# A change to a kernel

A Trainium2 kernel in Tile. Each change is traced through the code before it is run; then its result is given, and at the end why.

## The inputs

From the reference program:

~~~python
D_MODEL = 1024
BATCH = 1
SEQ = 1024
DEPTH = 1
DEC_BATCH = 8
DEC_SEQ = 8
PAST_LEN = 4096
PAGE_SIZE = 128
HEAD_DIM = 64
CONV_WIDTH = 3
A_WIDTH = D_MODEL // 4
B_HEADS = (3 * D_MODEL // 8) // HEAD_DIM
C_Q_HEADS = (3 * D_MODEL // 8) // HEAD_DIM
C_KV_HEADS = C_Q_HEADS // 3
B_WIDTH = B_HEADS * HEAD_DIM
C_WIDTH = C_Q_HEADS * HEAD_DIM
C_KV_WIDTH = C_KV_HEADS * HEAD_DIM
MIX_WIDTH = A_WIDTH + B_WIDTH + C_WIDTH
IN_WIDTH = 3 * A_WIDTH + 3 * B_WIDTH + C_WIDTH + 2 * C_KV_WIDTH
DILATIONS = ((128, 1), (512, 4), (2048, 16))
B_WINDOW_MAX = 2048
C_WINDOW = 128
BLOCK = 128
D_FF = -(-8 * D_MODEL // (3 * 256)) * 256
EPS = 1e-6
ATTN_SCALE = HEAD_DIM ** -0.5
kernel_name = "hybrid_conv_dilated_swa_decoder_step"
_drawn_inputs = setup_inputs
def setup_inputs(seed: int = 0) -> dict:
    key = jax.random.key(seed)
    ks = iter(jax.random.split(key, 32))
    nrm = lambda shape, scale=1.0: jax.random.normal(next(ks), shape, jnp.float32) * scale
    wb = min(B_WINDOW_MAX, PAST_LEN)
    wc = min(C_WINDOW, PAST_LEN)
    return {
        "x_prompt": nrm((BATCH, SEQ, D_MODEL)),
        "x_sample": nrm((DEC_BATCH, DEC_SEQ, D_MODEL)),
        "state_conv": nrm((DEPTH, DEC_BATCH, CONV_WIDTH - 1, A_WIDTH)),
        "cache_b_k": nrm((DEPTH, DEC_BATCH, wb, B_HEADS, HEAD_DIM)),
        "cache_b_v": nrm((DEPTH, DEC_BATCH, wb, B_HEADS, HEAD_DIM)),
        "cache_c_k": nrm((DEPTH, DEC_BATCH, wc, C_KV_HEADS, HEAD_DIM)),
        "cache_c_v": nrm((DEPTH, DEC_BATCH, wc, C_KV_HEADS, HEAD_DIM)),
        "c_prompt": nrm((BATCH, D_MODEL)),
        "c_sample": nrm((DEC_BATCH, D_MODEL)),
        "w_mod": nrm((DEPTH, D_MODEL, 6 * D_MODEL), 0.5 * D_MODEL ** -0.5),
        "b_mod": nrm((DEPTH, 6 * D_MODEL), 0.02),
        "norm_mix": 1.0 + nrm((DEPTH, D_MODEL), 0.02),
        "norm_ffn": 1.0 + nrm((DEPTH, D_MODEL), 0.02),
        "w_in": nrm((DEPTH, D_MODEL, IN_WIDTH), D_MODEL ** -0.5),
        "conv_w": nrm((DEPTH, CONV_WIDTH, A_WIDTH), CONV_WIDTH ** -0.5),
        "sinks": nrm((DEPTH, C_Q_HEADS)),
        "w_out": nrm((DEPTH, MIX_WIDTH, D_MODEL), MIX_WIDTH ** -0.5),
        "w_gate_up": nrm((DEPTH, D_MODEL, 2 * D_FF), D_MODEL ** -0.5),
        "w_down": nrm((DEPTH, D_FF, D_MODEL), D_FF ** -0.5),
        "norm_final": 1.0 + nrm((D_MODEL,), 0.02),
    }
def setup_inputs(seed=0):
    import zlib
    import numpy as np
    out = dict(_drawn_inputs(seed))
    spreads = {}
    factors = {'norm_ffn': 8.0, 'sinks': 8.0, 'norm_final': 2.833}
    for name, (base, spread) in spreads.items():
        noise = np.random.default_rng([zlib.crc32(name.encode()), seed]).standard_normal(out[name].shape)
        drawn = base * np.exp(spread * noise) if base else spread * noise
        out[name] = __import__('jax').numpy.asarray(drawn.astype(out[name].dtype))
    for name, factor in factors.items():
        out[name] = (out[name] * factor).astype(out[name].dtype)
    return out
~~~

## The kernel

This version passes the check below. Parts that the changes do not touch are left out, as marked.

~~~python
from contextlib import ExitStack
import numpy as np
import concourse.bass as bass
import concourse.tile as tile
from concourse import mybir
F32 = mybir.dt.float32
F32R = mybir.dt.float32r
AF = mybir.ActivationFunctionType
OP = mybir.AluOpType
PSUM = bass.MemoryType.PSUM
D = 1024
KC = 8
SEQ = 1024
NS = 64
T = SEQ + NS
DB = 8
DS = 8
WB = 2048
MRAW = 16
ORDER0 = "x0 m0 w0 x1 x2 m1 x3 x4 m2 w1 x5 x6 m3 x7 w2 m4 m5 m6 m7".split()
EARLY = 3
SHB = "toto"
SQ_AFTER = ((0,), (1,), (2,), (3,), (4,), (5,), (6,), (7,))
RSTD_AFTER = 7
RSTD_P = 0
RAWB = 5
SPB = 4
HRAW = 7
SMB = 2
PTB = 1
MODN = (1, 1, 2, 0, 1, 1, 0, 1, 1, 2, 2, 2)
MOD2 = 0
NPRE = 2
UB = 1
NEARLY = 1
SILU = True
FADD = ("gggggggg", "gggggggg", "vvvvvvvv")
FPOOL = ((1, 3, 5, 7), (1, 3, 5, 7), (2, 5, 7))
NADD = tuple("gggggggg")
NSUB = tuple("gggggggg")
NPRI = 0
MERGE = (0,) * 16
# ... lines 43 to 45 left out
DFF = 2816
NFF = DFF // 128
EPS = 1e-6
BIG = 1.0e30
GRP = ((0, 366), (366, 366), (732, 356))
NB = 10
CONV_C = ((), (), ())
CONV_B = ((), (), (0, 1))
FF_GROUPS = ((0, 4), (20, 2), (4, 4), (8, 4), (12, 4), (16, 4))
def build(nc, tc, d):
    st = tc.tile_pool
    with st(name="const", bufs=1) as cst, st(name="rows", bufs=1) as rows, \
            st(name="act", bufs=1) as actp, st(name="stream", bufs=1) as stream, \
            st(name="psum", bufs=1, space=PSUM) as psum:
        _build(nc, tc, d, cst, rows, actp, stream, psum)
def _build(nc, tc, d, cst, rows, actp, stream, psum):
    V, S, G, PE, SP = nc.vector, nc.scalar, nc.gpsimd, nc.tensor, nc.sync
    state = {"n": 0, "copies": [], "sub": SUB1, "nb": 0}
    start = ExitStack()
    stp = start.enter_context(tc.tile_pool(name="start", bufs=1))
    def ps_tile(tag):
        bufs = {"g": 3, "s": 2, "t": 2, "o": 1}[tag]
        return psum.tile([128, 512], F32, tag=tag, bufs=bufs, name="ps_" + tag)
    def row(name):
        return rows.tile([128, T], F32, tag="row", bufs=10, name=name)
    def act_tile():
        return actp.tile([128, 2, KC, 366], F32R, tag="act", bufs=3, name="act")
    def halves(raw, cols, pool, tag, bufs, sub, sp=None):
        if sp is None:
            sp = pool.tile([128, 2, 512], F32R, tag=tag, bufs=bufs, name=tag)
        S.activation(sp[:, 0, :cols], raw[:, :cols], AF.Copy)
        sub.tensor_tensor(sp[:, 1, :cols], raw[:, :cols], sp[:, 0, :cols].bitcast(F32), op=OP.subtract)
        return sp
    def load(src, cols=512, pool=None, tag="wraw", bufs=RAWB):
        raw = (pool or stream).tile([128, 512], F32, tag=tag, bufs=bufs, name=tag)
        SP.dma_start(raw[:, :cols], src)
        return raw
    def split(src, sp=None):
        state["n"] += 1
        return halves(load(src), 512, stream, "wsp", SPB, G if state["n"] % state["sub"] == 0 else V, sp)
    def next_copy(after):
        if state["copies"]:
            with tc.issue_after(after.ins):
                dst, src = state["copies"].pop(0)
                S.dma_start(dst, src)
# ... lines 91 to 102 left out
    cT = stp.tile([128, KC, 9], F32, name="cT")
    S.dma_start(cT, d["cT"])
    sel = cst.tile([128, 9], F32, name="sel")
    S.dma_start(sel, d["sel"])
    ident = cst.tile([128, 128], F32, name="ident")
# ... lines 108 to 110 left out
    def mod_load(t, pool, bufs, tag="mraw"):
        mraw[t] = [load(d["wmod"][t, q], 512, pool, tag, bufs) for q in range(4)]
    biasT = cst.tile([128, 48], F32, name="biasT")
    G.dma_start(biasT, d["bT"])
    gT = cst.tile([128, 24], F32, name="gT")
    G.dma_start(gT, d["gT"])
    convw = cst.tile([128, 2, 3], F32, name="convw")
    G.dma_start(convw, d["convw"])
    sinkB = cst.tile([128, 6], F32, name="sinkB")
    G.dma_start(sinkB, d["sinkB"])
    sinkS = cst.tile([128, 3], F32, name="sinkS")
    G.dma_start(sinkS, d["sinkS"])
    ones = cst.tile([128, 1], F32, name="ones")
# ... lines 124 to 128 left out
    MOD = cst.tile([128, 48, 9], F32, name="MOD")
    csil = cst.tile([128, KC, 32], F32, name="csil")
    V.memset(csil, 0.0)
    S.activation(csil[:, :, 0:9], cT, AF.Silu)
    smp = {}
    for n in ("kc", "vc", "qc0", "qc1", "qc2", "k0", "q0", "v0", "k1", "q1", "v1", "k2", "q2", "v2"):
        smp[n] = cst.tile([128, NS], F32, name="smp_" + n)
    mixS = cst.tile([128, 8, NS], F32, name="mixS")
    mixs = [mixS[:, i, :] for i in range(8)]
    def bc(ap):
        return ap.to_broadcast([128, DB, DS])
    def bi(ap):
        return ap.rearrange("p (b i) -> p b i", b=DB)
    def modb(blk):
        return MOD[:, blk, 1:9][:, :, None].to_broadcast([128, DB, DS])
    MOD_TILES = [(8 + 2 * k, 9 + 2 * k) for k in range(4)] + [(2 * k, 1 + 2 * k) for k in range(4)] + \
                [(16 + 2 * k, 17 + 2 * k) for k in range(4)] + \
                [(24 + k, 32 + k) for k in range(8)] + [(40 + 2 * k, 41 + 2 * k) for k in range(4)]
    def mod_tile(t, bank="g"):
        ps = ps_tile(bank)
        raws = mraw.pop(t)
        first = None
        for k in range(2):
            for q in (3, 2, 1, 0):
                with tc.issue_after(first.ins) if first is not None else ExitStack():
                    ins = PE.matmul(ps[32 * q:32 * q + 32, :256], lhsT=csil[:, 2 * q + k, :],
                                    rhs=raws[q][:, k * 256:k * 256 + 256], start=(k == 0), stop=(k == 1))
                first = first or ins
        mod_out(t, ps, 128, ps)
    def mod_out(t, ps, m, ps2):
        ev = cst.tile([128, 256], F32, tag="modev", bufs=1, name="modev")
# ... lines 160 to 163 left out
        for j, blk in enumerate(MOD_TILES[t]):
# ... lines 165 to 169 left out
            else:
                V.tensor_scalar(MOD[:, blk, :], ps2[:, 256 + j * 16:265 + j * 16], biasT[:, blk:blk + 1], None,
                                op0=OP.add)
    def mm3(ps, sp, kcs, a, n, koff=0, first=True, last=True, acol=None):
        m = len(kcs)
        for j, (wk, ak) in enumerate(kcs):
            w_hi, w_lo = sp(0, wk), sp(1, wk)
            PE.matmul(ps[:, :n], lhsT=w_hi, rhs=a(0, ak), start=first and j == 0, stop=False)
            PE.matmul(ps[:, :n], lhsT=w_hi, rhs=a(1, ak), start=False, stop=False)
            PE.matmul(ps[:, :n], lhsT=w_lo, rhs=a(0, ak), start=False, stop=last and j == m - 1)
    def wsel(sp):
        w = sp.rearrange("p h (k c) -> p h k c", c=128)
        return lambda h, k: w[:, h, k, :]
    def asel(acts, g):
        n = GRP[g][1] + (state["nb"] if acts is h and g == 2 else 0)
        return n, lambda h, k: acts[g][:, h, k, :n]
    def gemm(src, acts, gs, evac):
        pss = {g: ps_tile("g") for g in gs}
        for hf in range(2):
            w = src(hf) if callable(src) else split(src[hf])
            for g in gs:
                n, a = asel(acts, g)
                mm3(pss[g], wsel(w), [(k, hf * 4 + k) for k in range(4)], a, n, first=(hf == 0), last=(hf == 1))
                if hf:
                    ins = evac(pss[g], g)
        return ins
    def inv_rms(pool, sums, n):
        v = pool.tile([128, n], F32, tag="ir_v", bufs=2, name="ir_v")
        y = pool.tile([128, n], F32, tag="ir_y", bufs=2, name="ir_y")
        t = pool.tile([128, n], F32, tag="ir_t", bufs=2, name="ir_t")
        V.tensor_scalar(v, sums, 1.0 / D, EPS, op0=OP.mult, op1=OP.add)
        S.activation(y, v, AF.Sqrt)
        V.reciprocal(y, y)
        V.tensor_mul(t, y, y)
        V.tensor_mul(t, t, v)
        V.tensor_scalar(t, t, -0.5, 1.5, op0=OP.mult, op1=OP.add)
        V.tensor_mul(y, y, t)
        return y
    h = [act_tile() for _ in range(3)]
    wraw = {}
    def early_split(b, i):
        state["n"] += 1
        raw = wraw[b, i] = load(d["w_in"][b, i], 512, stp, "eraw", 2 * EARLY)
        return halves(raw, 512, stream, "wsp", SPB, G if state["n"] % state["sub"] == 0 else V)
# ... lines 214 to 223 left out
    acc = stp.tile([128, 1152], F32, name="acc0")
    G.memset(acc[:, T:], 1.0)
    gps = [[ps_tile("g") for _ in range(3)], [ps_tile("s"), ps_tile("s"), ps_tile("t")]]
    def square(k):
        if k == 0:
            S.activation(acc[:, :T], xr[0], AF.Square)
        else:
            sq = row("sq")
            S.activation(sq, xr[k], AF.Square)
            V.tensor_add(acc[:, :T], acc[:, :T], sq)
    def first_rstd():
# ... lines 235 to 237 left out
        rr = inv_rms(stp, pss[:, :9], 9)
        rrow = row("rrow")
        for g in range(3):
            ps = ps_tile("o")
# ... lines 242 to 248 left out
    for k in range(KC):
# ... lines 250 to 252 left out
        ts = stp.tile([128, NS], F32, tag="tsx", bufs=2, name="tsx")
        V.tensor_tensor(bi(ts), bi(r[:, SEQ:]), modb(8 + k), op=OP.mult)
        for g, (c0, n) in enumerate(GRP):
# ... lines 256 to 271 left out
    def bias_tile():
        return cst.tile([128, 9], F32, tag="bias", bufs=4, name="bias")
    def evac_norm(ps, g, r, s, b, scale=None):
        c0, n = GRP[g]
        m = min(n, SEQ - c0)
        if g == 2:
            if state["nb"]:
                S.activation(b, ps[:, n:n + 9], AF.Copy, scale=scale or 1.0)
            if scale:
                V.scalar_tensor_tensor(s, ps[:, m:n], scale, rrow[:, SEQ:], op0=OP.mult, op1=OP.mult)
            else:
                V.tensor_tensor(s, ps[:, m:n], rrow[:, SEQ:], op=OP.mult)
        return V.tensor_tensor(r[:, c0:c0 + m], ps[:, :m], rrow[:, c0:c0 + m], op=OP.mult)
    def bias_s(b):
        return b[:, 1:9][:, :, None].to_broadcast([128, DB, DS])
    def evac_plain(ps, g, r, s, b, scale=None):
        c0, n = GRP[g]
        m = min(n, SEQ - c0)
        evac_norm(ps, g, r, s, b, scale)
        return add_bias(g, r, s, b, scale)
    def add_bias(g, r, s, b, scale):
        c0, n = GRP[g]
        m = min(n, SEQ - c0)
        ins = S.activation(r[:, c0:c0 + m], r[:, c0:c0 + m], AF.Identity, bias=b[:, 0:1], scale=scale or 1.0)
        if g == 2:
            V.tensor_tensor(bi(s), bi(s), bias_s(b), op=OP.add)
        return ins
    def proj(blk, evac):
        return gemm(d["w_in"][blk], h, (2, 0, 1), evac)
# ... lines 301 to 303 left out
    def late_mod(n):
        for _ in range(min(n, len(mods))):
            t = mods.pop(0)
            mod_load(t, stream, RAWB, "wraw")
            mod_tile(t)
    def proj_plain(blk, name):
        r = prow[name] = row("p_" + name)
        b = bias_tile()
        scale = -0.125 if name[0] == "q" else None
        next_copy(proj(blk, lambda ps, g: evac_plain(ps, g, r, smp[name], b, scale)))
        late_mod(MODN[prow_n[0]])
        prow_n[0] += 1
    early = [("kc", None), ("vc", None), ("qc0", -0.125), ("qc1", -0.125)][:EARLY]
    for i, (name, scale) in enumerate(early):
        r = prow[name] = row("p_" + name)
        if i < 2:
            for g in range(3):
                evac_norm(gps[i][g], g, r, smp[name], None, scale)
        else:
            gemm(lambda hf: early_split(i, hf), h, range(3),
                 lambda ps, g: evac_norm(ps, g, r, smp[name], None, scale))
    shT = stp.tile([128, KC, 32], F32, name="shT")
# ... lines 326 to 331 left out
    c0 = GRP[2][1]
# ... lines 333 to 336 left out
    for i, (name, scale) in enumerate(early):
        ps = ps_tile(SHB[i % 4])
        first = None
        for hf in range(2):
# ... lines 341 to 345 left out
        ev = stp.tile([128, 128], F32, tag="bev", bufs=2, name="bev")
# ... lines 347 to 353 left out
    mix = [None] * 8
    def conv_steps(a):
        u, cv = row("u"), row("cv")
        mix[a] = cv
        ext = cst.tile([128, DB, 10], F32, tag="ext", bufs=1, name="ext")
# ... lines 359 to 362 left out
        def times(ps, g, t, b, y, ys):
            c0, n = GRP[g]
            m = min(n, SEQ - c0)
            evac_norm(ps, g, t, t[:, SEQ:], b)
            ins = V.scalar_tensor_tensor(y[:, c0:c0 + m], t[:, c0:c0 + m], b[:, 0:1], y[:, c0:c0 + m],
                                         op0=OP.add, op1=OP.mult)
            if g == 2:
                V.tensor_tensor(bi(t[:, SEQ:]), bi(t[:, SEQ:]), bias_s(b), op=OP.add)
                V.tensor_tensor(ys, y[:, SEQ:], t[:, SEQ:], op=OP.mult)
            return ins
# ... lines 373 to 376 left out
        V.tensor_scalar(cv[:, :SEQ], u[:, :SEQ], w[2], None, op0=OP.mult)
        V.scalar_tensor_tensor(cv[:, 1:SEQ], u[:, 0:SEQ - 1], w[1], cv[:, 1:SEQ], op0=OP.mult, op1=OP.add)
        V.scalar_tensor_tensor(cv[:, 2:SEQ], u[:, 0:SEQ - 2], w[0], cv[:, 2:SEQ], op0=OP.mult, op1=OP.add)
        cs = bi(cv[:, SEQ:])
        V.tensor_scalar(cs, ext[:, :, 2:10], w[2], None, op0=OP.mult)
# ... lines 382 to 388 left out
    def conv(*a):
        for i in a:
            for _ in convs[i]:
                pass
    with tc.tile_pool(name="attn", bufs=1) as at:
        maskB = at.tile([128, SEQ], F32, name="maskB")
        SP.dma_start(maskB, d["maskB"])
        maskC = at.tile([128, 256], F32, name="maskC")
        SP.dma_start(maskC, d["maskC"])
        def kv_stacks(kn, vn):
            kr, vr = prow[kn], prow[vn]
            KH = []
            KL = at.tile([128, SEQ], F32R, tag="KL", bufs=1, name="KL")
            for hd in range(2):
                kh = at.tile([128, SEQ], F32R, tag="KH", bufs=2, name="KH")
                o = 64 * hd
                S.activation(kh[o:o + 64, :], kr[o:o + 64, :SEQ], AF.Copy)
                G.dma_start(kh[64 - o:128 - o, :], kh[o:o + 64, :])
                G.tensor_tensor(KL[o:o + 64, :], kr[o:o + 64, :SEQ], kh[o:o + 64, :].bitcast(F32),
                                op=OP.subtract)
                KH.append(kh)
            Vt = at.tile([128, 8, 2, 2, 64], F32R, tag="V", bufs=1, name="Vt")
            for q in range(2):
                ps = ps_tile("t")
                for k in range(4):
                    PE.transpose(ps[:, k * 128:(k + 1) * 128], vr[:, (q * 4 + k) * 128:(q * 4 + k + 1) * 128],
                                 ident)
                pv = ps.rearrange("p (k h d) -> p k h d", k=4, h=2)
                S.activation(Vt[:, q * 4:q * 4 + 4, :, 0, :], pv, AF.Copy)
                V.tensor_tensor(Vt[:, q * 4:q * 4 + 4, :, 1, :], pv,
                                Vt[:, q * 4:q * 4 + 4, :, 0, :].bitcast(F32), op=OP.subtract)
            return KH, KL, Vt
        def attend(qn, stacks, mixrow, sinks=None):
# ... lines 422 to 424 left out
            for hd in range(2):
                o = 64 * hd
                for j in range(4):
                    QS = at.tile([128, 256], F32R, tag="QS", bufs=3, name="QS")
                    qsrc = qr[o:o + 64, 256 * j:256 * j + 256]
                    S.activation(QS[o:o + 64, :], qsrc, AF.Copy)
                    G.tensor_tensor(QS[64 - o:128 - o, :], qsrc, QS[o:o + 64, :].bitcast(F32),
                                    op=OP.subtract)
                    P = []
                    for qi in range(2):
                        i = 2 * j + qi
                        k0 = max(0, i - 1) if windowed else 0
                        nk = (i + 1 - k0) * 128
                        Sb = at.tile([128, 1024], F32, tag="S", bufs=3, name="Sb")
                        st = at.tile([128, 8], F32, tag="st", bufs=4, name="st")
                        if nk <= 512:
                            segs = [(0, nk)]
                        else:
                            a = (nk // 256 + 1) // 2 * 256 if nk % 512 else 512
# ... lines 444 to 466 left out
                        S.activation(Sb[:, :ne], Sb[:, :ne], AF.Exp, scale=-1.0, bias=m,
                                     accum_out=st[:, 3:4])
                        V.reciprocal(st[:, 4:5], st[:, 3:4])
                        V.tensor_scalar(Sb[:, :nk], Sb[:, :nk], st[:, 4:5], None, op0=OP.mult)
                        P.append((Sb, k0))
                    po = ps_tile("o")
                    if windowed:
                        todo = [(2 * j, (0, 1)), (2 * j + 1, (1,))]
# ... lines 475 to 481 left out
                    for ch in chunks:
# ... lines 483 to 490 left out
                        PT = at.tile([128, 2, 512], F32R, tag="PT", bufs=3, name="PT")
                        S.activation(PT[:, 0, :col], pt[:, :col], AF.Copy)
                        V.tensor_tensor(PT[:, 1, :col], pt[:, :col], PT[:, 0, :col].bitcast(F32), op=OP.subtract)
                        for kb, c0, qis in lay:
# ... lines 495 to 501 left out
                    tmp = at.tile([64, 256], F32, tag="fold", bufs=2, name="fold")
# ... lines 503 to 506 left out
        SP.dma_start(d["kc_n"], smp["kc"])
        SP.dma_start(d["vc_n"], smp["vc"])
        stacks = kv_stacks("kc", "vc")
        for j in range(3):
            if 2 + j >= EARLY:
                proj_plain(2 + j, f"qc{j}")
            mix[5 + j] = prow[f"qc{j}"]
            attend(f"qc{j}", stacks, mix[5 + j], [sinkB[:, j:j + 1], sinkB[:, 3 + j:4 + j]])
# ... lines 515 to 526 left out
    mx, x1 = {}, {}
    def split_mix(g, dst):
        c0, n = GRP[g]
        m = min(n, SEQ - c0)
        for k in range(KC):
            S.activation(dst[:, 0, k, :m], mix[k][:, c0:c0 + m], AF.Copy)
            V.tensor_tensor(dst[:, 1, k, :m], mix[k][:, c0:c0 + m], dst[:, 0, k, :m].bitcast(F32), op=OP.subtract)
            if m < n:
                S.activation(dst[:, 0, k, m:n], mixs[k], AF.Copy)
                V.tensor_tensor(dst[:, 1, k, m:n], mixs[k], dst[:, 0, k, m:n].bitcast(F32), op=OP.subtract)
    state["sub"] = SUB2
    samp = ExitStack()
    sm = samp.enter_context(tc.tile_pool(name="samp", bufs=1))
    maskS = sm.tile([128, 1424], F32, name="maskS")
    SP.dma_start(maskS, d["maskS"])
    bm = sm.tile([128, DB], F32, name="bm")
    SP.dma_start(bm, d["bm"])
    QZ = [sm.tile([128, DB, 32], F32, name=f"QZ{i}") for i in range(2)]
    for q in QZ:
        G.memset(q, 0.0)
    px = sm.tile([128, 128], F32, name="px")
    G.memset(px, 0.0)
    vn = sm.tile([128, 4, 128], F32, name="vn")
    G.memset(vn, 0.0)
    ps = ps_tile("t")
# ... lines 552 to 554 left out
    def spread_q(name):
        state["q"] = state.get("q", 0) + 1
        Q = QZ[state["q"] % 2]
        for hd in range(2):
            o = 64 * hd
            for par in range(2):
                G.tensor_copy(Q[o:o + 64, par::2, par * 16 + hd * 8:par * 16 + hd * 8 + 8],
                              bi(smp[name])[o:o + 64, par::2])
        return Q
    def stream_in(src, w, par, new=None):
        raw = sm.tile([128, 4, 264], F32, tag="raw", bufs=HRAW, name="raw")
        SP.dma_start(raw[:, :, :w], src)
        if new is not None:
            G.tensor_copy(raw[:, :, w:w + 8], bi(smp[new])[:, par::2])
        return raw
    def scores(ps, n, Q, keys):
        for par in range(2):
            for j in range(4):
                PE.matmul(ps[32 * j:32 * j + 32, :n], lhsT=Q[:, 2 * j + par, :], rhs=keys[par][:, j, :n],
                          start=(par == 0), stop=(par == 1))
    def mins(ps, n, dst, mask, init, out):
        V.tensor_tensor_reduce(dst, ps[:, :n], mask, scale=1.0, scalar=init, op0=OP.add, op1=OP.min, accum_out=out)
    def probs(Sb, nk, st, m, sink=None):
# ... lines 578 to 586 left out
        PT = sm.tile([128, 11, 128], F32, tag="PTs", bufs=PTB, name="PTs")
# ... lines 588 to 595 left out
    def weigh(PT, st, values, nt, new, idx):
# ... lines 597 to 603 left out
        ob = sm.tile([128, 256], F32, tag="ob", bufs=1, name="ob")
# ... lines 605 to 613 left out
    def new_st():
        return sm.tile([128, 8], F32, tag="stb", bufs=2, name="stb")
    def scores_tile():
        return sm.tile([128, 1296], F32, tag="SM", bufs=SMB, name="SM")
    def sample_steps():
        kc = [stream_in(d["cck"][:, par::2], 128, par, "kc") for par in range(2)]
        vc = [stream_in(d["ccv"][:, par::2], 128, par) for par in range(2)]
        for j in range(3):
# ... lines 622 to 625 left out
            PT = probs(Sb, 128, st, st[:, 2:3], sinkS[:, j:j + 1])
            weigh(PT, st, lambda par, k: vc[par][:, :, :128], 1, 0, 5 + j)
            yield
        for p in range(3):
# ... lines 630 to 640 left out
            PT = probs(Sb, 1280, st, st[:, 2:3])
            yield
            held = {}
            def values(par, k):
                if (par, k // 2) not in held:
                    src = d["bv0"][p][:, :, k:k + 2] if k < 8 else d["bv1"][p][:, :, k - 2:k]
                    held[par, k // 2] = stream_in(src[par::2].rearrange("b p k f -> p b (k f)"), 256, par)
                return held[par, k // 2][:, :, (k % 2) * 128:(k % 2) * 128 + 128]
            weigh(PT, st, values, 10, 1 + p, 2 + p)
            yield
    def w_out(m, gs):
        c0, c1 = GRP[gs[0]][0], GRP[gs[-1]][0] + GRP[gs[-1]][1]
        x1[m] = mix[m]
        SP.dma_start(x1[m][:, c0:c1], d["xT"][m][:, c0:c1])
        gemm(d["w_out"][m], mx, gs, lambda ps, g: add_gated(m, g, ps, 16))
    tsp = cst
    def add_gated(m, g, ps, gate):
        c0, n = GRP[g]
        k = min(n, SEQ - c0)
        ins = V.scalar_tensor_tensor(x1[m][:, c0:c0 + k], ps[:, :k], MOD[:, gate + m, 0:1],
                                     x1[m][:, c0:c0 + k], op0=OP.mult, op1=OP.add)
        if g == 2:
            t = tsp.tile([128, NS], F32, tag="ts", bufs=2, name="ts")
            V.tensor_tensor(bi(t), bi(ps[:, k:n]), modb(gate + m), op=OP.mult)
            ins = V.tensor_tensor(x1[m][:, SEQ:], x1[m][:, SEQ:], t, op=OP.add)
        return ins
    scratch = {}
    def eng(c):
        return G if c == "g" else V
    def tmp():
        if "ff" in scratch:
            return scratch["ff"].tile([128, 366], F32, tag="tmp", bufs=4, name="tmp")
        scratch["i"] = i = (scratch.get("i", 0) + 1) % 13
        return scratch["free"][:, 768 + 366 * i:768 + 366 * (i + 1)]
    def acc_tile(g):
        if "ff" in scratch:
            return scratch["ff"].tile([128, 384], F32, tag="acc", bufs=2, name="acc")
        return scratch["free"][:, 384 * g:384 * g + 384]
    def rstd(g, adds):
        c0, n = GRP[g]
        acc = acc_tile(g)
        G.memset(acc[:, n:], 1.0)
        S.activation(acc[:, :n], x1[0][:, c0:c0 + n], AF.Square)
        for k in range(1, KC):
            sq = tmp()
            S.activation(sq[:, :n], x1[k][:, c0:c0 + n], AF.Square)
            eng(adds[k]).tensor_add(acc[:, :n], acc[:, :n], sq[:, :n])
        ps = ps_tile("t" if "ff" in scratch else "g")
        for t in range(3):
            PE.matmul(ps[:, t:t + 1], lhsT=acc[:, t * 128:(t + 1) * 128], rhs=ones, start=True, stop=True)
        y = inv_rms(cst, ps[:, :3], 3)
        r = ps_tile("s" if "ff" in scratch else "g")
        for t in range(3):
            PE.matmul(r[:, t * 128:(t + 1) * 128], lhsT=y[:, t:t + 1].to_broadcast([128, 128]), rhs=ident,
                      start=True, stop=True)
        return r
    h2 = [None] * 3
    def second_norm(g):
        c0, n = GRP[g]
        m = min(n, SEQ - c0)
        r = rstd(g, NADD)
        h2[g] = act_tile()
        for k in range(KC):
            t = tmp()
            hi, lo = h2[g][:, 0, k, :n], h2[g][:, 1, k, :n]
            shift = MOD[:, 24 + k, 0:1]
            V.scalar_tensor_tensor(t[:, :m], x1[k][:, c0:c0 + m], MOD[:, 32 + k, 0:1], r[:, :m],
                                   op0=OP.mult, op1=OP.mult)
            S.activation(hi[:, :m], t[:, :m], AF.Identity, bias=shift)
            V.scalar_tensor_tensor(lo[:, :m], t[:, :m], shift, hi[:, :m].bitcast(F32), op0=OP.add, op1=OP.subtract)
            if g == 2:
                V.tensor_tensor(t[:, m:n], x1[k][:, c0 + m:c0 + n], r[:, m:n], op=OP.mult)
                V.tensor_tensor(bi(t[:, m:n]), bi(t[:, m:n]), modb(32 + k), op=OP.mult)
                V.tensor_tensor(bi(t[:, m:n]), bi(t[:, m:n]), modb(24 + k), op=OP.add)
                S.activation(hi[:, m:n], t[:, m:n], AF.Copy)
                G.tensor_tensor(lo[:, m:n], t[:, m:n], hi[:, m:n].bitcast(F32), op=OP.subtract)
    def gate_up(f, u, hh, gs, silu=True):
        def ev_gate(ps, g):
            c0, n = GRP[g]
            if silu:
                return S.activation(u[:, c0:c0 + n], ps[:, :n], AF.Silu)
            S.activation(u[:, c0:c0 + n], ps[:, :n], AF.Tanh, scale=0.5)
            return V.scalar_tensor_tensor(u[:, c0:c0 + n], u[:, c0:c0 + n], 1.0, ps[:, :n], op0=OP.add, op1=OP.mult)
        def ev_up(ps, g):
            c0, n = GRP[g]
            if silu:
                ins = V.tensor_tensor(u[:, c0:c0 + n], u[:, c0:c0 + n], ps[:, :n], op=OP.mult)
            else:
                ins = V.scalar_tensor_tensor(u[:, c0:c0 + n], u[:, c0:c0 + n], 0.5, ps[:, :n], op0=OP.mult, op1=OP.mult)
            if hh is not None:
                split_hid(u, hh, c0, n)
            return ins
        ins = gemm(d["w_gu"][f, 0], h2, gs, ev_gate)
        if f not in copied:
            copied.add(f)
            next_copy(ins)
            next_copy(ins) if f < 8 else None
        gemm(d["w_gu"][f, 1], h2, gs, ev_up)
    copied = set()
    def split_hid(u, hh, c0, n):
        S.activation(hh[:, 0, c0:c0 + n], u[:, c0:c0 + n], AF.Copy)
        V.tensor_tensor(hh[:, 1, c0:c0 + n], u[:, c0:c0 + n], hh[:, 0, c0:c0 + n].bitcast(F32), op=OP.subtract)
    def down(w, m, g, hid):
        c0, n = GRP[g]
        ps = ps_tile("g")
        mm3(ps, w, [(k, k) for k in range(len(hid))], lambda hl, k: hid[k][:, hl, c0:c0 + n], n)
        add_gated(m, g, ps, 40)
    def down_steps(f0, hid, gs):
        if len(hid) == 4:
            for m in range(KC):
                w = wsel(split(d["w_dn"][f0 // 4, m]))
                for g in gs:
                    down(w, m, g, hid)
                yield
            return
        for q in range(4):
            w = wsel(split(d["w_dl"][q]))
            for m in range(2 * q, 2 * q + 2):
                for g in gs:
                    down(lambda hl, k: w(hl, m % 2 * 2 + k), m, g, hid)
            yield
    def down_all(f0, hid, gs):
        for _ in down_steps(f0, hid, gs):
            pass
    def ahead_steps():
# ... lines 766 to 771 left out
        scratch["free"] = actp.tile([128, 2 * KC * 366], F32, tag="act", bufs=3, name="free")
# ... lines 773 to 775 left out
        with tc.high_priority(offset=NPRI):
            second_norm(0)
        yield
        with tc.high_priority(offset=NPRI):
            second_norm(1)
        yield
        flat = act_tile().rearrange("p h k c -> p (h k c)")
        hid = [flat[:, f * 1464:f * 1464 + 1464].rearrange("p (h c) -> p h c", h=2)
               for f in range(4)]
        for f0, nf in FF_GROUPS[:NEARLY]:
# ... lines 786 to 798 left out
    FE = FF_GROUPS[NEARLY][0]
    with tc.tile_pool(name="mid", bufs=1) as mid:
        scratch["ff"] = mid
        state["sub"] = SUB3
        mx[2] = mid.tile([128, 2, KC, 366], F32R, name="mx2")
        split_mix(2, mx[2])
        for m in range(KC):
            w_out(m, (2,))
        second_norm(2)
        first = [row("u_ff") for _ in range(NPRE)]
        for f, u in enumerate(first):
            gate_up(FE + f, u, None, (0, 1))
    with tc.tile_pool(name="ffn", bufs=1) as ff:
        scratch["ff"] = ff
        def hid_tile():
            return ff.tile([128, 2, T], F32R, tag="hid", bufs=5, name="hid")
        def u_tile():
            return ff.tile([128, T], F32, tag="u", bufs=UB, name="u")
        for f0, nf in FF_GROUPS[:NEARLY]:
            hid = []
            for f in range(nf):
                hh = hid_tile()
                gate_up(f0 + f, u_tile(), hh, (2,))
                hid.append(hh)
            down_all(f0, hid, (2,))
        for f0, nf in FF_GROUPS[NEARLY:]:
            hid = []
            for f in range(f0, f0 + nf):
# ... lines 827 to 830 left out
                else:
                    u, hh = u_tile(), hid_tile()
                    gate_up(f, u, hh, range(3))
                hid.append(hh)
            if (f0, nf) != FF_GROUPS[-1]:
                down_all(f0, hid, range(3))
        flat = act_tile().rearrange("p h k c -> p (h k c)")
        ws = []
        for m in range(KC):
            sp = None if m < SPB else flat[:, (m - SPB) * 1024:(m - SPB) * 1024 + 1024].rearrange(
                "p (h c) -> p h c", h=2)
            ws.append(wsel(split(d["w_dn"][f0 // 4, m], sp=sp)))
        for g, (c0, n) in enumerate(GRP):
            for m in range(KC):
                down(ws[m], m, g, hid)
            r = rstd(g, FADD[g])
            if FPOOL[g]:
                rs = ff.tile([128, 366], F32, tag="rs", bufs=1, name="rs")
                S.activation(rs[:, :n], r[:, :n], AF.Copy)
            for k in range(KC):
                y, gain = x1[k][:, c0:c0 + n], gT[:, 16 + k:17 + k]
# ... lines 852 to 858 left out
def _w_blocks(w, cols):
    return np.stack([w[:, c].reshape(2, 4, 128, 128).transpose(0, 2, 1, 3).reshape(2, 128, 512) for c in cols])
def _c_head_cols(base):
    return [np.concatenate([base + 64 * j + np.arange(64), base + 64 * (3 + j) + np.arange(64)]) for j in range(3)]
# ... lines 863 to 890 left out
def _chunks(v, n):
    return v.reshape(n, 128).T
def _mod_blocks():
    return [(8 + 2 * k, 9 + 2 * k) for k in range(4)] + [(2 * k, 1 + 2 * k) for k in range(4)] + \
        [(16 + 2 * k, 17 + 2 * k) for k in range(4)] + \
        [(24 + k, 32 + k) for k in range(8)] + [(40 + 2 * k, 41 + 2 * k) for k in range(4)]
def kernel(**inputs):
# ... lines 898 to 901 left out
    w_in = a["w_in"][0]
# ... lines 903 to 909 left out
    w_out = a["w_out"][0][perm]
# ... lines 911 to 915 left out
    cv = a["cache_b_v"][0].reshape(8, 128, 2, 8, 3, 128).transpose(2, 4, 0, 1, 3, 5)
# ... lines 917 to 929 left out
        w_in=_w_blocks(w_in, cols),
        w_out=_w_blocks(w_out, [128 * m + ar for m in range(8)]),
# ... lines 932 to 946 left out
    for k, v in arrays.items():
        d[k] = nc.dram_tensor("in_" + k, v.shape, mybir.dt.from_np(v.dtype), kind="ExternalInput").ap()
    for k, s in outs.items():
        d[k] = nc.dram_tensor("out_" + k, s, F32, kind="ExternalOutput").ap()
# ... lines 951 to 958 left out
    def prompt(t, hds):
        return t.reshape(hds * 64, -1).T.reshape(1, 1, -1, hds, 64)
    def new(t, hds):
        return t.reshape(hds * 64, 8, 8).transpose(1, 2, 0).reshape(8, 8, hds * 64)
    def window(av, bvv, n):
        bvv = np.concatenate([bvv, n[:, None]], axis=1)
        return np.stack([av, bvv], axis=2).reshape(1, 8, 2048, 6, 64)
# ... lines 966 to 973 left out
    return tuple(np.ascontiguousarray(t) for t in res)
~~~

## The check

Each version is built for the chip and then run in the instruction-level simulator with its race detector on. The run must end, and the outputs must be finite and agree with the reference within bounds. A version can fail by a data race, a semaphore race, a deadlock, NaN or inf, wrong values, a read of memory that it has not written, or a refusal by the build. The simulator fills memory that was never written with NaN and refuses most reads of bytes that still belong to an earlier tile. Tile gives a tile its slot at its first write; tiles of one tag take their slots in the order in which the code first writes them, while other ready work may be reordered; a deadlock over slots is found when the kernel is built.

## Change 1, to the kernel above

~~~diff
--- before.py
+++ after.py
@@ -17,12 +17,26 @@
 DS = 8
 WB = 2048
 MRAW = 16
-ORDER0 = "x0 m0 w0 x1 x2 m1 x3 x4 m2 w1 x5 x6 m3 x7 w2 m4 m5 m6 m7".split()
-EARLY = 3
+ORDER0 = "x0 m0 w0 x1 x2 m1 x3 x4 m2 w1 x5 x6 m3 x7 w2 m4 m5 m6 m7".replace("w2 ", "").split()
+EARLY = 2
+ROWS = 10
+TMB = 3
+CVE = tuple("v")[0]
+MIXE = tuple("gggggggg")
+SBB = 3
+PTP = 2
+QSB = 3
+STB = 4
+NORM = tuple("vvvvvvvv")
+NORMW = tuple("vv")
+MRB = 4
+WPRI = 0
+Q0_FIRST = True
+RB = "oto"
 SHB = "toto"
 SQ_AFTER = ((0,), (1,), (2,), (3,), (4,), (5,), (6,), (7,))
 RSTD_AFTER = 7
-RSTD_P = 0
+RSTD_P = 500
 RAWB = 5
 SPB = 4
 HRAW = 7
@@ -30,8 +44,7 @@
 PTB = 1
 MODN = (1, 1, 2, 0, 1, 1, 0, 1, 1, 2, 2, 2)
 MOD2 = 0
-NPRE = 2
-UB = 1
+NPRE = 3
 NEARLY = 1
 SILU = True
 FADD = ("gggggggg", "gggggggg", "vvvvvvvv")
@@ -51,6 +64,7 @@
 NB = 10
 CONV_C = ((), (), ())
 CONV_B = ((), (), (0, 1))
+LAST = ((0, 416), (416, 416), (832, 256))
 FF_GROUPS = ((0, 4), (20, 2), (4, 4), (8, 4), (12, 4), (16, 4))
 def build(nc, tc, d):
     st = tc.tile_pool
@@ -63,11 +77,13 @@
     state = {"n": 0, "copies": [], "sub": SUB1, "nb": 0}
     start = ExitStack()
     stp = start.enter_context(tc.tile_pool(name="start", bufs=1))
+    def eng(c):
+        return G if c == "g" else V
     def ps_tile(tag):
         bufs = {"g": 3, "s": 2, "t": 2, "o": 1}[tag]
         return psum.tile([128, 512], F32, tag=tag, bufs=bufs, name="ps_" + tag)
     def row(name):
-        return rows.tile([128, T], F32, tag="row", bufs=10, name=name)
+        return rows.tile([128, T], F32, tag="row", bufs=ROWS, name=name)
     def act_tile():
         return actp.tile([128, 2, KC, 366], F32R, tag="act", bufs=3, name="act")
     def halves(raw, cols, pool, tag, bufs, sub, sp=None):
@@ -82,7 +98,9 @@
         return raw
     def split(src, sp=None):
         state["n"] += 1
-        return halves(load(src), 512, stream, "wsp", SPB, G if state["n"] % state["sub"] == 0 else V, sp)
+        raw = load(src)
+        with tc.high_priority(offset=WPRI):
+            return halves(raw, 512, stream, "wsp", SPB, G if state["n"] % state["sub"] == 0 else V, sp)
     def next_copy(after):
         if state["copies"]:
             with tc.issue_after(after.ins):
@@ -238,7 +256,7 @@
         rr = inv_rms(stp, pss[:, :9], 9)
         rrow = row("rrow")
         for g in range(3):
-            ps = ps_tile("o")
+            ps = ps_tile(RB[g])
             for t in range(3):
                 PE.matmul(ps[:, t * 128:(t + 1) * 128],
                           lhsT=rr[:, 3 * g + t:3 * g + t + 1].to_broadcast([128, 128]), rhs=ident,
@@ -296,8 +314,8 @@
         if g == 2:
             V.tensor_tensor(bi(s), bi(s), bias_s(b), op=OP.add)
         return ins
-    def proj(blk, evac):
-        return gemm(d["w_in"][blk], h, (2, 0, 1), evac)
+    def proj(blk, evac, gs=(2, 0, 1)):
+        return gemm(d["w_in"][blk], h, gs, evac)
     prow = {}
     prow_n = [0]
     mods = list(range(8, 24))
@@ -310,18 +328,20 @@
         r = prow[name] = row("p_" + name)
         b = bias_tile()
         scale = -0.125 if name[0] == "q" else None
+        if blk == 2:
+            proj(blk, lambda ps, g: evac_norm(ps, g, r, smp[name], b, scale), range(3))
+            for g in range(3):
+                ins = add_bias(g, r, smp[name], b, scale)
+            next_copy(ins)
+            return
         next_copy(proj(blk, lambda ps, g: evac_plain(ps, g, r, smp[name], b, scale)))
         late_mod(MODN[prow_n[0]])
         prow_n[0] += 1
-    early = [("kc", None), ("vc", None), ("qc0", -0.125), ("qc1", -0.125)][:EARLY]
+    early = [("kc", None), ("vc", None)]
     for i, (name, scale) in enumerate(early):
         r = prow[name] = row("p_" + name)
-        if i < 2:
-            for g in range(3):
-                evac_norm(gps[i][g], g, r, smp[name], None, scale)
-        else:
-            gemm(lambda hf: early_split(i, hf), h, range(3),
-                 lambda ps, g: evac_norm(ps, g, r, smp[name], None, scale))
+        for g in range(3):
+            evac_norm(gps[i][g], g, r, smp[name], None, scale)
     shT = stp.tile([128, KC, 32], F32, name="shT")
     G.memset(shT, 0.0)
     for t in range(4, 8):
@@ -374,7 +394,10 @@
         yield
         V.tensor_copy(ext[:, :, 2:10], bi(u[:, SEQ:]))
         w = [convw[:, a, i:i + 1] for i in range(3)]
-        V.tensor_scalar(cv[:, :SEQ], u[:, :SEQ], w[2], None, op0=OP.mult)
+        if CVE == "s":
+            S.activation(cv[:, :SEQ], u[:, :SEQ], AF.Copy, scale=w[2])
+        else:
+            eng(CVE).tensor_scalar(cv[:, :SEQ], u[:, :SEQ], w[2], None, op0=OP.mult)
         V.scalar_tensor_tensor(cv[:, 1:SEQ], u[:, 0:SEQ - 1], w[1], cv[:, 1:SEQ], op0=OP.mult, op1=OP.add)
         V.scalar_tensor_tensor(cv[:, 2:SEQ], u[:, 0:SEQ - 2], w[0], cv[:, 2:SEQ], op0=OP.mult, op1=OP.add)
         cs = bi(cv[:, SEQ:])
@@ -425,7 +448,7 @@
             for hd in range(2):
                 o = 64 * hd
                 for j in range(4):
-                    QS = at.tile([128, 256], F32R, tag="QS", bufs=3, name="QS")
+                    QS = at.tile([128, 256], F32R, tag="QS", bufs=QSB, name="QS")
                     qsrc = qr[o:o + 64, 256 * j:256 * j + 256]
                     S.activation(QS[o:o + 64, :], qsrc, AF.Copy)
                     G.tensor_tensor(QS[64 - o:128 - o, :], qsrc, QS[o:o + 64, :].bitcast(F32),
@@ -435,8 +458,8 @@
                         i = 2 * j + qi
                         k0 = max(0, i - 1) if windowed else 0
                         nk = (i + 1 - k0) * 128
-                        Sb = at.tile([128, 1024], F32, tag="S", bufs=3, name="Sb")
-                        st = at.tile([128, 8], F32, tag="st", bufs=4, name="st")
+                        Sb = at.tile([128, 1024], F32, tag="S", bufs=SBB, name="Sb")
+                        st = at.tile([128, 8], F32, tag="st", bufs=STB, name="st")
                         if nk <= 512:
                             segs = [(0, nk)]
                         else:
@@ -467,7 +490,11 @@
                         S.activation(Sb[:, :ne], Sb[:, :ne], AF.Exp, scale=-1.0, bias=m,
                                      accum_out=st[:, 3:4])
                         V.reciprocal(st[:, 4:5], st[:, 3:4])
-                        V.tensor_scalar(Sb[:, :nk], Sb[:, :nk], st[:, 4:5], None, op0=OP.mult)
+                        e = NORM[i] if not windowed else NORMW[qi]
+                        if e == "s":
+                            S.activation(Sb[:, :nk], Sb[:, :nk], AF.Copy, scale=st[:, 4:5])
+                        else:
+                            eng(e).tensor_scalar(Sb[:, :nk], Sb[:, :nk], st[:, 4:5], None, op0=OP.mult)
                         P.append((Sb, k0))
                     po = ps_tile("o")
                     if windowed:
@@ -488,7 +515,7 @@
                                 Sb, k0 = P[qi]
                                 PE.transpose(pt[:, col:col + 128], Sb[:, (kb - k0) * 128:(kb - k0 + 1) * 128], ident)
                                 col += 128
-                        PT = at.tile([128, 2, 512], F32R, tag="PT", bufs=3, name="PT")
+                        PT = at.tile([128, 2, 512], F32R, tag="PT", bufs=PTP, name="PT")
                         S.activation(PT[:, 0, :col], pt[:, :col], AF.Copy)
                         V.tensor_tensor(PT[:, 1, :col], pt[:, :col], PT[:, 0, :col].bitcast(F32), op=OP.subtract)
                         for kb, c0, qis in lay:
@@ -506,9 +533,11 @@
         SP.dma_start(d["cv_p"], prow["vc"][:, SEQ - 128:SEQ])
         SP.dma_start(d["kc_n"], smp["kc"])
         SP.dma_start(d["vc_n"], smp["vc"])
+        if Q0_FIRST:
+            proj_plain(2, "qc0")
         stacks = kv_stacks("kc", "vc")
         for j in range(3):
-            if 2 + j >= EARLY:
+            if j or not Q0_FIRST:
                 proj_plain(2 + j, f"qc{j}")
             mix[5 + j] = prow[f"qc{j}"]
             attend(f"qc{j}", stacks, mix[5 + j], [sinkB[:, j:j + 1], sinkB[:, 3 + j:4 + j]])
@@ -530,7 +559,8 @@
         m = min(n, SEQ - c0)
         for k in range(KC):
             S.activation(dst[:, 0, k, :m], mix[k][:, c0:c0 + m], AF.Copy)
-            V.tensor_tensor(dst[:, 1, k, :m], mix[k][:, c0:c0 + m], dst[:, 0, k, :m].bitcast(F32), op=OP.subtract)
+            eng(MIXE[k]).tensor_tensor(dst[:, 1, k, :m], mix[k][:, c0:c0 + m], dst[:, 0, k, :m].bitcast(F32),
+                                       op=OP.subtract)
             if m < n:
                 S.activation(dst[:, 0, k, m:n], mixs[k], AF.Copy)
                 V.tensor_tensor(dst[:, 1, k, m:n], mixs[k], dst[:, 0, k, m:n].bitcast(F32), op=OP.subtract)
@@ -652,53 +682,53 @@
         c0, c1 = GRP[gs[0]][0], GRP[gs[-1]][0] + GRP[gs[-1]][1]
         x1[m] = mix[m]
         SP.dma_start(x1[m][:, c0:c1], d["xT"][m][:, c0:c1])
-        gemm(d["w_out"][m], mx, gs, lambda ps, g: add_gated(m, g, ps, 16))
+        gemm(d["w_out"][m], mx, gs, lambda ps, g: add_gated(m, GRP[g], ps, 16))
     tsp = cst
-    def add_gated(m, g, ps, gate):
-        c0, n = GRP[g]
+    def add_gated(m, rng, ps, gate):
+        c0, n = rng
         k = min(n, SEQ - c0)
         ins = V.scalar_tensor_tensor(x1[m][:, c0:c0 + k], ps[:, :k], MOD[:, gate + m, 0:1],
                                      x1[m][:, c0:c0 + k], op0=OP.mult, op1=OP.add)
-        if g == 2:
+        if k < n:
             t = tsp.tile([128, NS], F32, tag="ts", bufs=2, name="ts")
             V.tensor_tensor(bi(t), bi(ps[:, k:n]), modb(gate + m), op=OP.mult)
             ins = V.tensor_tensor(x1[m][:, SEQ:], x1[m][:, SEQ:], t, op=OP.add)
         return ins
     scratch = {}
-    def eng(c):
-        return G if c == "g" else V
     def tmp():
         if "ff" in scratch:
-            return scratch["ff"].tile([128, 366], F32, tag="tmp", bufs=4, name="tmp")
+            return scratch["ff"].tile([128, 416], F32, tag="tmp", bufs=TMB, name="tmp")
         scratch["i"] = i = (scratch.get("i", 0) + 1) % 13
         return scratch["free"][:, 768 + 366 * i:768 + 366 * (i + 1)]
     def acc_tile(g):
         if "ff" in scratch:
             return scratch["ff"].tile([128, 384], F32, tag="acc", bufs=2, name="acc")
         return scratch["free"][:, 384 * g:384 * g + 384]
-    def rstd(g, adds):
-        c0, n = GRP[g]
-        acc = acc_tile(g)
-        G.memset(acc[:, n:], 1.0)
+    def rstd(rng, adds, acc):
+        c0, n = rng
+        nt = (n + 127) // 128
+        if n < nt * 128:
+            G.memset(acc[:, n:nt * 128], 1.0)
         S.activation(acc[:, :n], x1[0][:, c0:c0 + n], AF.Square)
         for k in range(1, KC):
             sq = tmp()
             S.activation(sq[:, :n], x1[k][:, c0:c0 + n], AF.Square)
             eng(adds[k]).tensor_add(acc[:, :n], acc[:, :n], sq[:, :n])
         ps = ps_tile("t" if "ff" in scratch else "g")
-        for t in range(3):
+        for t in range(nt):
             PE.matmul(ps[:, t:t + 1], lhsT=acc[:, t * 128:(t + 1) * 128], rhs=ones, start=True, stop=True)
-        y = inv_rms(cst, ps[:, :3], 3)
+        y = inv_rms(cst, ps[:, :nt], nt)
         r = ps_tile("s" if "ff" in scratch else "g")
-        for t in range(3):
+        for t in range(nt):
             PE.matmul(r[:, t * 128:(t + 1) * 128], lhsT=y[:, t:t + 1].to_broadcast([128, 128]), rhs=ident,
                       start=True, stop=True)
         return r
     h2 = [None] * 3
-    def second_norm(g):
+    def second_rstd(g):
+        return rstd(GRP[g], NADD, acc_tile(g))
+    def second_norm(g, r):
         c0, n = GRP[g]
         m = min(n, SEQ - c0)
-        r = rstd(g, NADD)
         h2[g] = act_tile()
         for k in range(KC):
             t = tmp()
@@ -740,24 +770,24 @@
     def split_hid(u, hh, c0, n):
         S.activation(hh[:, 0, c0:c0 + n], u[:, c0:c0 + n], AF.Copy)
         V.tensor_tensor(hh[:, 1, c0:c0 + n], u[:, c0:c0 + n], hh[:, 0, c0:c0 + n].bitcast(F32), op=OP.subtract)
-    def down(w, m, g, hid):
-        c0, n = GRP[g]
+    def down(w, m, rng, hid):
+        c0, n = rng
         ps = ps_tile("g")
         mm3(ps, w, [(k, k) for k in range(len(hid))], lambda hl, k: hid[k][:, hl, c0:c0 + n], n)
-        add_gated(m, g, ps, 40)
+        add_gated(m, rng, ps, 40)
     def down_steps(f0, hid, gs):
         if len(hid) == 4:
             for m in range(KC):
                 w = wsel(split(d["w_dn"][f0 // 4, m]))
                 for g in gs:
-                    down(w, m, g, hid)
+                    down(w, m, GRP[g], hid)
                 yield
             return
         for q in range(4):
             w = wsel(split(d["w_dl"][q]))
             for m in range(2 * q, 2 * q + 2):
                 for g in gs:
-                    down(lambda hl, k: w(hl, m % 2 * 2 + k), m, g, hid)
+                    down(lambda hl, k: w(hl, m % 2 * 2 + k), m, GRP[g], hid)
             yield
     def down_all(f0, hid, gs):
         for _ in down_steps(f0, hid, gs):
@@ -773,11 +803,10 @@
         for m in range(KC):
             w_out(m, (0, 1))
             yield
-        with tc.high_priority(offset=NPRI):
-            second_norm(0)
+        r = [second_rstd(g) for g in range(2)]
         yield
-        with tc.high_priority(offset=NPRI):
-            second_norm(1)
+        for g in range(2):
+            second_norm(g, r[g])
         yield
         flat = act_tile().rearrange("p h k c -> p (h k c)")
         hid = [flat[:, f * 1464:f * 1464 + 1464].rearrange("p (h c) -> p h c", h=2)
@@ -804,7 +833,7 @@
         split_mix(2, mx[2])
         for m in range(KC):
             w_out(m, (2,))
-        second_norm(2)
+        second_norm(2, second_rstd(2))
         first = [row("u_ff") for _ in range(NPRE)]
         for f, u in enumerate(first):
             gate_up(FE + f, u, None, (0, 1))
@@ -812,13 +841,11 @@
         scratch["ff"] = ff
         def hid_tile():
             return ff.tile([128, 2, T], F32R, tag="hid", bufs=5, name="hid")
-        def u_tile():
-            return ff.tile([128, T], F32, tag="u", bufs=UB, name="u")
         for f0, nf in FF_GROUPS[:NEARLY]:
             hid = []
             for f in range(nf):
                 hh = hid_tile()
-                gate_up(f0 + f, u_tile(), hh, (2,))
+                gate_up(f0 + f, row("u"), hh, (2,))
                 hid.append(hh)
             down_all(f0, hid, (2,))
         for f0, nf in FF_GROUPS[NEARLY:]:
@@ -829,7 +856,7 @@
                     split_hid(u, hh, 0, GRP[2][0])
                     gate_up(f, u, hh, (2,))
                 else:
-                    u, hh = u_tile(), hid_tile()
+                    u, hh = row("u"), hid_tile()
                     gate_up(f, u, hh, range(3))
                 hid.append(hh)
             if (f0, nf) != FF_GROUPS[-1]:
@@ -840,12 +867,12 @@
             sp = None if m < SPB else flat[:, (m - SPB) * 1024:(m - SPB) * 1024 + 1024].rearrange(
                 "p (h c) -> p h c", h=2)
             ws.append(wsel(split(d["w_dn"][f0 // 4, m], sp=sp)))
-        for g, (c0, n) in enumerate(GRP):
+        for g, (c0, n) in enumerate(LAST):
             for m in range(KC):
-                down(ws[m], m, g, hid)
-            r = rstd(g, FADD[g])
+                down(ws[m], m, (c0, n), hid)
+            r = rstd((c0, n), FADD[g], ff.tile([128, 512], F32, tag="lacc", bufs=1, name="lacc"))
             if FPOOL[g]:
-                rs = ff.tile([128, 366], F32, tag="rs", bufs=1, name="rs")
+                rs = ff.tile([128, 416], F32, tag="rs", bufs=1, name="rs")
                 S.activation(rs[:, :n], r[:, :n], AF.Copy)
             for k in range(KC):
                 y, gain = x1[k][:, c0:c0 + n], gT[:, 16 + k:17 + k]
~~~

### Trace

1. The hunks in order.
- Constants: `ORDER0` loses "w2 ", `EARLY` goes 3 to 2, and knobs are added (`ROWS = 10`, `TMB = 3`, `PTP = 2`, `RB = "oto"`). `RSTD_P = 500`, `NPRE` goes 2 to 3, `UB` is removed, and `LAST` is added.
- `eng` moves up. `row` takes `bufs=ROWS`. `split` puts `halves` under `tc.high_priority(offset=WPRI)`, with `WPRI = 0`.
- `first_rstd`: PSUM tags o, t, o replace o, o, o.
- `proj`, `proj_plain`: qc0 gets its own branch; the early list has two entries.
- Conv, NORM and MIXE: engine selections. QS, S, st and PT counts become knobs, and PT falls from 3 to 2.
- `add_gated`, `down`, `rstd` take a column range. `second_norm` is split in two.
- FFN: `u_tile` gives way to `row("u")`, and the last group runs over `LAST` with a 512-column `lacc`.

2. Is anything still waiting for w2 or a third early block? `early` now has only kc and vc, both evacuated from `gps[0]` and `gps[1]`. `early_split` has no printed caller left. The code that reads `ORDER0` is partly left out, but removing the w2 entry agrees with `EARLY = 2`.

3. Who writes qc0's row and bias? `proj_plain(2, "qc0")` calls `gemm` with g = 0, 1, 2. `evac_norm` at g = 2 writes `b` under `state["nb"]`, whose setting is left out. The three `add_bias` calls follow, and each reads `b[:, 0:1]` after that write. With `Q0_FIRST`, the loop skips j = 0 and calls blocks 3 and 4, so `prow["qc0"]` is present before `attend`. This closes on the call placed before `kv_stacks`.

4. Is `RB` able to overfill PSUM? Tags are fixed at 3 + 2 + 2 + 1 = 8 tiles of 512 fp32, one 2 KiB bank each, and the letters only choose among them. g = 0 takes o, g = 1 takes t, and g = 2 takes o after it is evacuated. `gps` holds all three g, both s and one t, which leaves one t and o. The statistics tile's tag is in an omitted line, so no fault is asserted there.

5. Are the engine choices legal? `MIXE` sends the subtract to GpSimd: `mix[k]` is a row tile and `dst` is an act or mid tile, all SBUF. The Trainium skill's PSUM page bars GpSimd only from PSUM. `CVE`, `NORM` and `NORMW` are all "v", so those instructions match the old ones.

6. Does `LAST` cover all 1088 columns? 0–416, 416–832, 832–1088. For n = 416, `nt` = 4, and the memset fills columns 416–512 of `lacc`, so the four 128-column reads are written. `r` has 4 × 128 = 512 columns, one bank. For (832, 256), `nt` = 2 with no padding, and k = min(256, 192) = 192, so 64 sample columns go through `ts`. `tmp` and `rs` are 416 wide. For `GRP` tiles of 366 and 356, nt = 3 matches the 384-column `acc`. The widths close.

7. Can two `second_rstd` calls exhaust tag g? The first needs a sums tile then r0. The second needs sums and r1, while r0 stays live. At most r0, sums and r1 are live against three buffers. `tmp` slices belong to one tile, and their reuse is an ordinary tracked dependency.

8. How many `row` tiles must live at once? `w_out` has `x1[m] = mix[m]` for m = 0..7. `mix[0]` and `mix[1]` are `row("cv")`, and `mix[5..7]` are `row("p_qc…")`. `mix[2..4]` are assigned in omitted lines, but `split_mix` slices every entry over the prompt columns, and `w_out` loads columns up to 1088 into each. The old count is consistent with eight rows: 8 plus `NPRE = 2` gives exactly `bufs=10`. All eight x1 rows remain live until the final `down`, `rstd` and output use.

9. What happens in "mid"? `first = [row("u_ff") for _ in range(NPRE)]` now makes three. First writes:
- f = 0: `ev_gate` writes u_ff0, slot 9 of 10.
- f = 1: u_ff1, slot 10 of 10.
- f = 2: u_ff2 needs an eleventh slot.

Which of the ten can be released? The x1 rows are needed by the final sweep. The u_ff rows hold gate·up for columns 0–732 and are consumed at `split_hid(u, hh, 0, GRP[2][0])`, followed by `gate_up(f, u, hh, (2,))`, in the loop over `FF_GROUPS[NEARLY:]`. The branch condition is omitted, but that pair of lines is its body.

10. Could the scheduler reach that consumer first by reordering? Before it, the code runs `for f0, nf in FF_GROUPS[:NEARLY]`, group (0, 4), where each trip does `gate_up(f0 + f, row("u"), hh, (2,))`. These four `row("u")` tiles come after u_ff2 in the tag's first-write order, so they cannot take a slot before it does. Their `split_hid` calls are the first writes of four `hid` tiles. The hid tile paired with u_ff0 is later in the `hid` order, so it cannot pass those four. The chain is therefore:
- u_ff2 waits for u_ff0, u_ff1 or an x1 row to be released, and u_ff1's hid tile comes after u_ff0's;
- u_ff0 waits for its hid tile's write;
- that hid tile waits for the first four hid tiles;
- those wait for `row("u")`;
- `row("u")` waits for u_ff2.

The x1 rows wait for everything. This is a closed cycle.

11. Does it rest only on the third prefetched row? With u_ff0 and u_ff1 alone, rows already stand at 10 of 10, and the first `row("u")` would need an eleventh. Previously that scratch came from the separate tag `u` with `bufs=UB`. The removed `u_tile` thus took away the independent slot, and `ROWS` stayed at 10. The shortage exists at two places.

12. Is block `FE + f` valid? FE = `FF_GROUPS[1][0]` = 20, so f = 0, 1, 2 gives 20, 21, 22, while `NFF` = 2816 / 128 = 22 permits 0..21. Then `d["w_gu"][22, 0]` names a block past the weights. The array's construction is omitted, and the Trainium skill does not say what indexing a DRAM view past its end does. If the index is checked, the build stops there during tracing. This is a second fault of `NPRE = 3`, with an outcome not fixed by the printed lines.

13. Weighing. The range arithmetic, PSUM counts and moved qc0 hold up. The row tag does not: eight x1 rows and two prefetched rows fill ten slots, and both the third prefetch and the FFN scratch ask for more, in an order that no release can satisfy. Block index 22 may be refused earlier, but that rests on an unseen shape and on the builder. The forecast is a slot deadlock found when the kernel is built.

Verdict before the run: it deadlocks (chance of passing: 3 in 100).

### Result

The version was refused by the build.

~~~text
IndexError: index 22 for dimension 0 is out of range [0, 22) for [22, 2, 2, 128, 512]. Note bass does not support negative indexing.
  line 979, in kernel: build(nc, tc, d)
  line 74, in build: _build(nc, tc, d, cst, rows, actp, stream, psum)
  line 839, in _build: gate_up(FE + f, u, None, (0, 1))
  line 763, in gate_up: ins = gemm(d["w_gu"][f, 0], h2, gs, ev_gate)
~~~

## Trying a fix

Step 12 found it: `gate_up(FE + f, ...)` with f = 2 is the message's index 22, against 22 blocks in `d["w_gu"]`. `NPRE` must be at most 2, the group's size. Step 11's shortage then remains, so the first FFN loop needs scratch outside the full row tag.

~~~diff
--- before.py
+++ after.py
@@ -45,5 +45,5 @@
 MODN = (1, 1, 2, 0, 1, 1, 0, 1, 1, 2, 2, 2)
 MOD2 = 0
-NPRE = 3
+NPRE = 2
 NEARLY = 1
 SILU = True
@@ -846,5 +846,6 @@
             for f in range(nf):
                 hh = hid_tile()
-                gate_up(f0 + f, row("u"), hh, (2,))
+                u = ff.tile([128, T], F32, tag="u", bufs=1, name="u")
+                gate_up(f0 + f, u, hh, (2,))
                 hid.append(hh)
             down_all(f0, hid, (2,))
~~~

Blocks 20 and 21 are valid. Eight x1 rows and two u_ff rows fill `ROWS = 10`; the first loop now uses its own slot, and later `row("u")` calls reuse the consumed u_ff rows. The extra 4352 bytes per partition replace the removed tile, while `tmp` shrinks and `lacc` replaces two `acc` slots, so ffn should fit. The remaining risk is a left-out line that depends on the new `LAST` ranges or `RSTD_P`. Chance of passing: 83 in 100.

The patched version passed the check.

The run confirms that the two edits together pass the check; the patched version was not run on a chip. The index fault is cured: blocks 20 and 21 exist. The row shortage was never reached by a run, so the separate `u` slot is not proven necessary; the count also takes `mix[2]` to `mix[4]` as rows, which rests on left-out lines. That later `row("u")` calls reuse the `u_ff` rows rests on a branch whose condition is left out. Given up are the third prefetch, which named no block, and shared row scratch in the first FFN loop.

## Why change 1 failed

The rule that decides is the bounds check on a DRAM index while the Python traces instructions; the refusal shows it. The extent could be read beforehand from `NFF = DFF // 128` and from the counts in `FF_GROUPS`. Before the change, `NPRE` equalled the size of the group where the prefetch starts, so the expression stopped at the last block.

On a chip. The build refuses this version, so no program exists and nothing reaches a chip.

The trace in hindsight. Step 12 computed the right index, but step 13 put it second because it "rests on an unseen shape and on the builder". The printed `NFF` and `FF_GROUPS` already gave the block count. The order was also available: indexing happens as the Python runs, whereas slots are scheduled on leaving the TileContext, after `_build` has returned. A bad index is therefore met before any slot deadlock. Step 13 allowed that the index "may be refused earlier" but still forecast the deadlock.

Steps 8 to 11 argue a shortage of rows. The arithmetic holds as far as the printed lines go, but no run tested that deadlock: tracing stopped earlier in the failing version, and the patched version gives the first FFN loop a slot of its own.

To carry over. When a trip count is raised, run each index expression that depends on it to the last trip against the extent of the array that it indexes. Rank an indexing fault met while tracing ahead of a slot deadlock found by the scheduler.
